# A change to a kernel

A Trainium2 kernel in raw Bass. Each change is traced through the code before it is run; then its result is given, and at the end why.

## The inputs

From the reference program:

~~~python
D_MODEL = 1024
BATCH = 1
SEQ = 256
DEPTH = 1
NORM_EPS = 1e-6
GDN_HEADS = 4
GDN_HEAD_DIM = 128
GDN_WIDTH = GDN_HEADS * GDN_HEAD_DIM
GDN_CONV = 4
GDN_CHUNK = 64
NSA_HEADS = 8
NSA_KV_GROUPS = 2
NSA_GROUP_HEADS = NSA_HEADS // NSA_KV_GROUPS
NSA_HEAD_DIM = 64
NSA_WIDTH = NSA_HEADS * NSA_HEAD_DIM
NSA_KV_WIDTH = NSA_KV_GROUPS * NSA_HEAD_DIM
CMP_BLOCK = 32
CMP_STRIDE = 16
CMP_HIDDEN = 128
SEL_BLOCK = 64
SEL_COUNT = 16
WINDOW = 512
Q_BLOCK = 128
ROPE_THETA = 500000.0
ROPE_DIM = NSA_HEAD_DIM // 4
FORCED_SCORE = 1000.0
NEG_INF = -1e30
FFN_HIDDEN = -(-8 * D_MODEL // (3 * 256)) * 256
IN_SIZES = (3 * GDN_WIDTH, GDN_WIDTH, GDN_HEADS, GDN_HEADS,
            NSA_WIDTH, NSA_KV_WIDTH, NSA_KV_WIDTH, NSA_KV_WIDTH, NSA_KV_WIDTH, NSA_KV_WIDTH, NSA_KV_WIDTH,
            3 * NSA_HEADS, D_MODEL, D_MODEL)
IN_WIDTH = 4 * GDN_WIDTH + 2 * GDN_HEADS + NSA_WIDTH + 6 * NSA_KV_WIDTH + 3 * NSA_HEADS + 2 * D_MODEL
D_MIX = D_MODEL
HEAD_DIM = 64
TOP_K = 2
def setup_inputs(seed=0):
    out = dict(first_inputs(seed))
    for name, value in second_inputs(seed + 1).items():
        if name != "x":
            out[name + "_2"] = value
    return out
def setup_inputs(seed=0):
    import zlib
    import numpy as np
    out = dict(_drawn_inputs(seed))
    spreads = {}
    factors = {'cmp_pos_k': 8.0,
     'cmp_pos_v': 5.399,
     'f_b_in_2': 2.828,
     'f_freq_2': 3.152,
     'norm2_g_2': 3.166,
     'b_group_2': 5.32,
     'b_router_2': 6.145,
     'final_g_2': 2.954}
    for name, (base, spread) in spreads.items():
        noise = np.random.default_rng([zlib.crc32(name.encode()), seed]).standard_normal(out[name].shape)
        drawn = base * np.exp(spread * noise) if base else spread * noise
        out[name] = jnp.asarray(drawn.astype(out[name].dtype))
    for name, factor in factors.items():
        out[name] = (out[name] * factor).astype(out[name].dtype)
    return out
~~~

## The kernel

This version passes the check below. Parts that the changes do not touch are left out, as marked.

~~~python
from contextlib import ExitStack
import concourse.bass as bass
from concourse import mybir
F32 = mybir.dt.float32
I32 = mybir.dt.int32
ALU = mybir.AluOpType
ACT = mybir.ActivationFunctionType
AX_X = mybir.AxisListType.X
P = 128
T = 256
NB = T // P
D = 1024
KT = D // P
H_GDN, DH_GDN = 4, 128
CHUNK = 64
N_CHUNK = T // CHUNK
QKV = 3 * H_GDN * DH_GDN
CT = QKV // P
TAPS = 4
NSA_H, NSA_G, NSA_D = 8, 2, 64
NSA_R = NSA_H // NSA_G
ROPE_HALF = NSA_D // 8
N_HEADS64 = NSA_H + 6 * NSA_G
CMP_BLOCK, CMP_STRIDE = 32, 16
# ... lines 25 to 29 left out
DH2 = 512
NHT = DH2 // P
N_EXP, N_GRP, EPG = 32, 4, 8
# ... lines 33 to 35 left out
EPS = 1e-6
NEG = -1e30
SLOTS = 6
BANK = 512
# ... lines 40 to 43 left out
(IDENT, CUM, SAME, STRICT, LEVEL0) = range(5)
# ... lines 45 to 47 left out
N_SQ = RANK + 1
C_MIX, C_FFN, C_N1, C_N2, C_MIXG = 0, 8, 16, 24, 32
C_CONV = 40
C_CONV2 = C_CONV + TAPS * CT
C_CONVB2 = C_CONV2 + 3 * CT
C_FBIAS = C_CONVB2 + CT
# ... lines 54 to 59 left out
N_COLS = C_FOLD + CAP
# ... lines 61 to 67 left out
SHARED = {
# ... lines 69 to 76 left out
    "attn_tensor": [("nq_turned", 2), ("nk_turned", 1), ("pairs_made", 1), ("hid_made", 2), ("kv_cmp_made", 1)],
    "attn_scalar": [("nq_ready", 2), ("nk_ready", 1), ("hid_ready", 2)],
    "attn_vector": [("pairs_ready", 1), ("hid_zeroed", 1), ("hid_rep_ready", 1), ("kv_cmp_ready", 1)],
# ... lines 80 to 90 stand in the diff
PLACE = {stage: (name, sum(n for _, n in stages[:i])) for name, stages in SHARED.items() for i, (stage, _) in enumerate(stages)}
def since(stage, n):
    return PLACE.get(stage, (stage, 0))[1] + n
# ... lines 94 to 101 left out
def spread(ap, axis, n):
    ap = ap.unsqueeze(axis)
    shape = list(ap.shape)
    shape[axis] = n
    return ap.broadcast_to(shape)
def two_layer_program(nc, dram, dump=None):
    with ExitStack() as ctx:
        sig = Signals(nc, ctx)
        def sb(name, *shape, dt=F32):
            return ctx.enter_context(nc.sbuf_tensor("sb_" + name, [P, *shape], dt))[:]
        ps = ctx.enter_context(nc.psum_tensor("ps", [P, 8, BANK], F32))[:]
        ring = sb("ring", SLOTS, 4096)
        squares = sb("squares", N_SQ, P)
        cols = sb("cols", N_COLS)
        rows = sb("rows", N_ROWS)
        x = sb("x", NB, D)
        hT = sb("hT", KT, T)
        stat = sb("stat", 16)
        own = sb("own", 6, 1024)
        raw = sb("raw", CT, T + TAPS - 1)
        silu_z = sb("silu_z", NB, 512)
        nsa = sb("nsa", NB, N_HEADS64, NSA_D)
        merge = sb("merge", NB, 2, D)
# ... lines 125 to 128 left out
        raw_flat = raw.rearrange("p c t -> p (c t)")
# ... lines 130 to 149 left out
        sq = lambda n: squares[:, n, :]
# ... lines 151 to 177 left out
        gatedT = ctx.enter_context(nc.sbuf_tensor("sb_gatedT", [P, 2, NB, FC // P, P], F32))[:]
# ... lines 179 to 189 left out
        nsa_flat = nsa.rearrange("p b h d -> p (b h d)")
        gatedT_flat = gatedT.rearrange("p i b f n -> p (i b f n)")
        emb, filt_in, filt_mid = gatedT_flat[0:33, 768:1024], small[0:33, 128:192], small[0:64, 192:320]
        w_route = sb("w_route", KT, N_GRP + N_EXP)
        kern = own[:, 4:6, :].rearrange("p d (b n) -> p d b n", b=NB)
        kern_abs = ring_units[:, 2:4, :].rearrange("p d (b n) -> p d b n", b=NB)
        arg, turns_, act_a = (gatedT_flat[0:64, n * T:(n + 1) * T] for n in range(3))
        filt_norm = small[:, 72:76]
        u2 = raw_flat[:, 0:CT * (T + 2)].rearrange("p (c t) -> p c t", t=T + 2)
        merge_flat = merge.rearrange("p b i n -> p (b i n)")
        m_unit = [merge_flat[:, n * 1024:(n + 1) * 1024] for n in range(4)]
        conv2 = merge_flat[:, 0:CT * T].rearrange("p (c t) -> p c t", t=T)
        zT = m_unit[1].rearrange("p (c t) -> p c t", t=T)
# ... lines 203 to 215 stand in the diff
        eq4, one_grp, eq, one1, one2, chosen = route(72, 8), route(80, 8), route(88, 64), route(152, 64), route(216, 64), route(280, 64)
        best = route(344, 2)
        ex = route(352, 10)
        shift, slot_of = route(368, 64), route(432, 64)
        vec = lambda n, w: raw_flat[:, n:n + w]
# ... lines 221 to 225 left out
        first, second = vec(1440, NB).rearrange("p (b e) -> p b e", e=1), vec(1442, NB).rearrange("p (b e) -> p b e", e=1)
# ... lines 227 to 229 left out
        xn = merge[:, :, 0, :]
# ... lines 231 to 235 left out
        zero = own[:, 3, 832:960]
        pick4 = [own[:, 4, 256 * n:256 * (n + 1)].rearrange("p (b j c) -> p b j c", b=NB, j=4) for n in range(2)]
        pickT = own[:, 4, 512:768].rearrange("p (b t) -> p b t", b=NB)
# ... lines 239 to 245 stand in the diff
            def gather(par):
                for b in range(NB):
                    for j in range(4):
# ... lines 249 to 251 left out
            def turn(bank, part):
                for c in range(2):
                    m = pe.transpose(ps[:, bank, c * P:(c + 1) * P], part[:, c * P:(c + 1) * P], ident)
# ... lines 255 to 283 left out
        def item_picks(dve, link, par):
            iota = rows[:, R_IOTA:R_IOTA + CAP]
            for b in range(NB):
# ... lines 287 to 289 left out
                at = NB + b
                dve.scalar_tensor_tensor(pick[par][:, b, :], iota, slots_of[:, at:at + 1], hit, ALU.is_equal, ALU.add)
                link(dve.tensor_scalar(other_w, iota, slots_of[:, at:at + 1], weights[:, at:at + 1], ALU.is_equal, ALU.mult))
                link(dve.tensor_tensor(hit_w, hit_w, other_w, ALU.add))
                dve.tensor_copy(pick4[par][:, b], spread(hit_w, 1, 4))
# ... lines 295 to 300 stand in the diff
                count[0] += 1
                ins.then_inc(sig(name), 1)
                eng.wait_ge(sig(name), count[0])
            return link
        stream = [("w_in", n) for n in range(11)] + [("cmp", 0), ("branch", 0), ("branch", 1), ("w_out", 0), ("w_out", 1)]
        where = {what: (n % 4, n // 4 + 1) for n, what in enumerate(stream)}
        def arrived(eng, what):
            slot, use = where[what]
            eng.wait_ge(sig(f"slot{slot}_loaded"), 16 * use)
            return ring[:, slot, :]
# ... lines 311 to 316 left out
        def _(sp):
            sp.dma_start(x, dram["x"]).then_inc(sig("x_loaded"), 16)
            sp.dma_start(squares, dram["squares"]).then_inc(sig("const_loaded"), 16)
            sp.dma_start(cols, dram["cols"]).then_inc(sig("const_loaded"), 16)
            for n, what in enumerate(stream):
                slot, use = where[what]
# ... lines 323 to 326 left out
                if kind == "w_in" and i == 6:
                    dst = dst.rearrange("p (k n) -> p k n", n=BANK)[:, :, 0:288]
                    src = dram["w_in"][i][:, :, 0:288]
                elif kind == "w_in":
                    src = dram["w_in"][i].rearrange("p k n -> p (k n)")
                elif kind == "cmp":
                    src = dram["cmp_w1"].rearrange("p v a n -> p (v a n)")
                elif kind == "branch":
                    src = dram["w_branch"][i].rearrange("p k n -> p (k n)")
                else:
                    src = dram["w_out"][i].rearrange("p k n -> p (k n)")
                sp.dma_start(dst, src).then_inc(sig(f"slot{slot}_loaded"), 16)
                if n == 1:
# ... lines 340 to 346 left out
                    sp.dma_start(w_route, dram["w_route"]).then_inc(sig("mix_const_loaded"), 16)
# ... lines 348 to 360 left out
            for name, dst in (("dft_inv", own[:, 2, :]), ("dft_time", own[:, 3, :])):
                sp.dma_start(dst, dram[name].rearrange("p a n -> p (a n)")).then_inc(sig("mix_const_loaded"), 16)
# ... lines 363 to 382 left out
            for c, slot in enumerate(IN2_SLOTS):
                if c == 3:
                    sp.wait_ge(sig("gu_made"), 2 * (N_FC - 1))
                sp.dma_start(ring[:, slot, :], dram["w_in2"][c].rearrange("p k n -> p (k n)")).then_inc(sig(f"slot{slot}_loaded"), 16)
# ... lines 387 to 394 stand in the diff
                        sp.wait_ge(sig("item_down_made"), done)
                    src = dram["w_exp"][expert].rearrange("p i n -> p (i n)")[:, n * 4096:(n + 1) * 4096] if isinstance(expert, int) \
                        else dram["w_exp"][bass.ds(expert, 1)].rearrange("e p i n -> p (e i n)")[:, n * 4096:(n + 1) * 4096]
# ... lines 398 to 405 stand in the diff
            sp.wait_ge(sig("table_ready"), since("table_ready", 1))
            sp.wait_ge(sig("item_down_made"), N_EXP)
            n_over = sp.value_load(table_i[0:1, 16:17], min_val=0, max_val=16)
            with sp.If(n_over > 0):
                with sp.Fori(0, n_over) as i:
                    sp.wait_ge(sig("over_next"), i + 1)
                    expert = sp.value_load(table_i[0:1, bass.ds(i, 1)], min_val=0, max_val=N_EXP - 1)
                    for n, slot in enumerate(ITEM_SLOTS[0]):
                        sp.dma_start(ring[:, slot, :], dram["w_exp"][bass.ds(expert, 1)].rearrange("e p i n -> p (e i n)")[:, n * 4096:(n + 1) * 4096])\
                          .then_inc(sig("over_loaded"), 16)
            sp.wait_ge(sig("out_ready"), NB)
            sp.dma_start(dram["out"], merge[:, :, 0, :]).then_inc(sig("out_stored"), 16)
            sp.wait_ge(sig("out_stored"), 16)
        @block.gpsimd
        def _(pool):
# ... lines 421 to 426 left out
            pool.memset(u2[:, :, T + 1:T + 2], 0.0).then_inc(sig("u2_padded"), 1)
        @block.tensor
        def _(pe):
            def transposes(bank, sources, signal):
                for n, s in enumerate(sources):
                    m = pe.transpose(ps[:, bank, n * P:(n + 1) * P], s, ident)
                m.then_inc(sig(signal), 1)
# ... lines 434 to 454 left out
            for c in range(3):
                w = arrived(pe, ("w_in", c)).rearrange("p (k n) -> p k n", n=BANK)
                for pr in range(2 * c, 2 * c + 2):
                    if pr >= 4:
                        pe.wait_ge(sig("qkv_out"), pr - 3)
# ... lines 460 to 476 left out
            pe.matmul(ps[:, 2, 8:16], sq(SAME), gt, start=True, stop=True).then_inc(sig("gc_ready"), 1)
# ... lines 478 to 495 left out
            for n, (src, done) in enumerate(((kT, "a_ready"), (vT, "qk_ready"))):
                pe.wait_ge(sig(done), since(done, 1))
# ... lines 498 to 504 left out
            def attention_step(t):
                if t == 0:
# ... lines 507 to 510 left out
                    for s in range(2):
                        for g in range(NSA_G):
                            for b in range(NB):
                                for l2 in range(2):
                                    at = (2 * s + g) * P + b * CHUNK
# ... lines 516 to 535 left out
                elif t == 4:
                    pe.wait_ge(sig("kv_cmp_ready"), since("kv_cmp_ready", 1))
                    pe.wait_ge(sig("nk_ready"), since("nk_ready", 1))
                    for b in range(NB):
                        for h in range(NSA_H):
                            r, g = h // NSA_G, h % NSA_G
                            gp = slice(g * NSA_D, (g + 1) * NSA_D)
                            at = (b * NSA_R + r) * CMP_STRIDE
# ... lines 544 to 742 left out
            def mix_weights(slot):
                pe.wait_ge(sig(f"slot{slot}_loaded"), 16 * (len(stream) // 4 + 1 if slot < 4 else 1))
            pe.wait_ge(sig("filter_loaded"), 64)
            for f in range(4):
                for n, (mat, b, d) in enumerate(((dft_fwd, 0, 0), (dft_fwd, 1, 0), (dft_bwd, 0, 1), (dft_bwd, 1, 1))):
                    m = pe.matmul(ps[:, f, :], mat[:, b, f * P:(f + 1) * P], kern[:, d, b, :], start=(n == 0), stop=(n == 3))
            m.then_inc(sig("kernF_made"), 1)
            for b in range(NB):
                pe.wait_ge(sig("x3_normed"), since("x3_normed", b + 1))
# ... lines 752 to 814 stand in the diff
                for half in range(2):
                    transposes(2 * b + half, [merge[:, b, 0, (4 * half + n) * P:(4 * half + n + 1) * P] for n in range(4)], "x4_turned")
            pe.wait_ge(sig("h4_ready"), since("h4_ready", 4))
            n = N_GRP + N_EXP
            for b in range(NB):
                for k in range(KT):
                    m = pe.matmul(ps[:, 4, b * n:(b + 1) * n], hT[:, k, b * P:(b + 1) * P], w_route[:, k, :], start=(k == 0), stop=(k == KT - 1))
            m.then_inc(sig("logits_made"), 1)
            pe.wait_ge(sig("chosen_ready"), since("chosen_ready", 1))
            pe.matmul(ps[:, 3, 0:32], sq(RANK), chosen[:, 0, :], start=True, stop=True)
            pe.matmul(ps[:, 3, 32:64], sq(ONES), chosen[:, 0, :], start=True, stop=False)
            pe.matmul(ps[:, 3, 32:64], sq(RANK), chosen[:, 1, :], start=False, stop=True)
            pe.matmul(ps[:, 3, 64:96], sq(ONES), chosen[:, 0, :], start=True, stop=False)
            pe.matmul(ps[:, 3, 64:96], sq(ONES), chosen[:, 1, :], start=False, stop=True).then_inc(sig("ranks_made"), 1)
# ... lines 829 to 836 left out
            def item(par, n, turn, last=False):
# ... lines 838 to 840 left out
                item_gate_up(par, ITEM_SLOTS[par]).then_inc(sig("item_gu_made"), 1)
# ... lines 842 to 853 left out
                item_down(ITEM_SLOTS[par][2]).then_inc(sig("item_down_made"), 1)
# ... lines 855 to 857 left out
                scatter(False, last).then_inc(sig("scattered"), 1)
# ... lines 859 to 865 left out
            with pe.If(n_over > 0):
                with pe.Fori(0, n_over) as i:
# ... lines 868 to 873 left out
                    item_gate_up(0, ITEM_SLOTS[0]).then_inc(sig("over_tensor"), 1)
# ... lines 875 to 877 left out
                    item_down(ITEM_SLOTS[0][2]).then_inc(sig("over_tensor"), 1)
# ... lines 879 to 881 left out
        def _(act):
            link = chain(act, "act_chain")
            def root(values, ready, n, done):
                act.wait_ge(sig(ready), since(ready, n))
                act.activation(values, values, ACT.Sqrt).then_inc(sig(done), 1)
            root(stat[:, 0:NB], "row_mean", 1, "row_root")
            act.wait_ge(sig("raw_padded"), 1)
            for pr in range(6):
                act.wait_ge(sig("qkv_projected"), pr + 1)
                act.activation(raw[:, 2 * pr:2 * pr + 2, TAPS - 1:], ps[:, 4 + pr % 4, :].rearrange("p (c t) -> p c t", t=T),
                               ACT.Copy).then_inc(sig("qkv_out"), 1)
# ... lines 893 to 895 left out
            for b in range(NB):
                columns_out(b, silu_z[:, b, :], ACT.Silu).then_inc(sig("projected_out"), 1)
# ... lines 898 to 903 left out
            for b in range(NB):
                columns_out(4 + b, flat[:, b, 512:1024], ACT.Copy).then_inc(sig("projected_out"), 1)
            for b in range(NB):
# ... lines 907 to 909 left out
                act.activation(ctl[:, b, 28:32], ps[:, 2 + b, 284:288], ACT.Copy).then_inc(sig("projected_out"), 1)
# ... lines 911 to 933 left out
            act.activation(norms, norms, ACT.Sqrt).then_inc(sig("norms_ready"), 1)
            merge_gates(12, 16)
            def attention_step(t):
                if t == 0:
# ... lines 938 to 942 left out
                    act.activation(nkT.rearrange("p s t -> p (s t)"), ps[:, 6, :], ACT.Copy).then_inc(sig("nk_ready"), 1)
# ... lines 944 to 949 left out
                elif t == 5:
                    act.wait_ge(sig("s_cmp_ready"), 1)
                    act.activation(p_cmp, p_cmp, ACT.Exp, scale=float(NSA_D) ** -0.5).then_inc(sig("exp_cmp_ready"), 1)
                elif t == 6:
                    act.wait_ge(sig("p_cmp_turned"), 1)
                    act.activation(p_cmpT.rearrange("p b t -> p (b t)"), ps[:, 7, 0:256], ACT.Copy).then_inc(sig("p_cmpT_ready"), 1)
                elif t == 9:
                    job_exp(0)
                elif t >= FIRST_TURN and (t - FIRST_TURN) % 2 == 0:
# ... lines 959 to 961 left out
                    act.activation(probsT[:, 0:n, :].rearrange("p h n -> p (h n)"), ps[:, 6:6 + n // 4, :].rearrange("p b n -> p (b n)"),
                                   ACT.Copy).then_inc(sig("probsT_ready"), 1)
# ... lines 964 to 973 left out
            for n in range(N_LEVEL):
# ... lines 975 to 977 left out
                act.activation(mid, pair(0), ACT.Copy).then_inc(sig("mid_ready"), 1)
# ... lines 979 to 982 left out
            act.activation(uu, pair(0), ACT.Copy).then_inc(sig("uw_ready"), 1)
            act.activation(wT, pair(2), ACT.Copy).then_inc(sig("uw_ready"), 1)
# ... lines 985 to 988 left out
            act.activation(o_sq, o_gdn, ACT.Square).then_inc(sig("o_squared"), 1)
# ... lines 990 to 994 left out
            act.activation(oaT.rearrange("p h (b t) -> p b h t", b=NB), pair(0), ACT.Copy).then_inc(sig("oa_ready"), 1)
# ... lines 996 to 1001 left out
            def plain_out(signal_in, signal_out):
                for n in range(4):
                    b, half = n // 2, n % 2
                    act.wait_ge(sig(signal_in), since(signal_in, n + 1))
                    act.activation(hT[:, 4 * half:4 * half + 4, b * P:(b + 1) * P],
                                   ps[:, n, :].rearrange("p (k t) -> p k t", t=P), ACT.Copy).then_inc(sig(signal_out), 1)
# ... lines 1008 to 1014 left out
            def ffn(s):
# ... lines 1016 to 1019 left out
                act.activation(gatedT[:, s.par].rearrange("p b f n -> p b (f n)"), ps[:, 2 * s.par:2 * s.par + 2, 0:FC], ACT.Copy)\
# ... lines 1021 to 1025 left out
            for src, ready, total in ((x[:, 0, :], 1, 0), (merge[:, 0, 0, :], 2, 4), (x[:, 1, :], 3, 1)):
                act.wait_ge(sig("x3_step"), ready)
                if ready > 1:
                    act.wait_ge(sig("x3_squared"), ready - 1)
# ... lines 1030 to 1064 stand in the diff
            def silu_gate():
                return act.activation(silu_g.rearrange("p (c h s) -> p c h s", c=2, h=2), by_tile(ps[:, 3, 0:256])[:, :, 0:2, :], ACT.Silu)
            def rows_part_out(n):
                act.wait_ge(sig("gathered"), n + 1)
                act.activation(rows_part, ps[:, 0, 0:256], ACT.Copy).then_inc(sig("rows_part_ready"), 1)
            def item_out(n, last=False):
                act.wait_ge(sig("item_gu_made"), n + 1)
                act.activation(gu_part, ps[:, 2, 0:256], ACT.Copy).then_inc(sig("gu_part_ready"), 1)
                if not last:
# ... lines 1074 to 1077 left out
                act.activation(down_part[:, 0:BANK], ps[:, 1, :], ACT.Copy).then_inc(sig("down_scalar"), 1)
# ... lines 1079 to 1090 left out
        def _(dve):
            link = chain(dve, "dve_chain")
            rows_scaled = [0]
            def row_scales(src, junk, ready=None):
# ... lines 1095 to 1098 left out
                dve.tensor_scalar(stat[:, 0:NB], stat[:, 0:NB], 1.0 / D, EPS, ALU.mult, ALU.add).then_inc(sig("row_mean"), 1)
# ... lines 1100 to 1112 left out
            for b in range(NB):
                dve.tensor_scalar(merge[:, b, 0, :], x[:, b, :], stat[:, b:b + 1], None, ALU.mult).then_inc(sig("x_normed"), 1)
# ... lines 1115 to 1117 left out
            for k in range(TAPS):
                for ct in range(CT):
                    tap = cols[:, C_CONV + k * CT + ct:C_CONV + k * CT + ct + 1]
                    src = raw[:, ct, k:k + T]
# ... lines 1122 to 1287 left out
            for c in range(N_CHUNK):
# ... lines 1289 to 1297 left out
                if c < N_CHUNK - 1:
# ... lines 1299 to 1301 left out
                    for h in range(H_GDN):
# ... lines 1303 to 1305 left out
                        else:
                            last = exp_gc[:, b, h, r.stop - 1:r.stop]
# ... lines 1308 to 1314 left out
            dve.tensor_scalar(o_ss, o_ss, 1.0 / DH_GDN, EPS, ALU.mult, ALU.add).then_inc(sig("o_mean"), 1)
# ... lines 1316 to 1320 left out
            dve.tensor_tensor(o_gdn, o_gdn, silu_z.rearrange("p b (h n) -> p b h n", h=H_GDN), ALU.mult).then_inc(sig("o_normed"), 1)
# ... lines 1322 to 1327 left out
            for b in range(NB):
                dve.wait_ge(sig("branch_made"), NB + b + 1)
                link(dve.tensor_tensor(merge[:, b, 1, :], merge[:, b, 1, :], halves(4 * b + 2), ALU.mult))
                dve.tensor_tensor(merge[:, b, 0, :], merge[:, b, 0, :], merge[:, b, 1, :], ALU.add).then_inc(sig("merged"), 1)
# ... lines 1332 to 1353 left out
            for b in range(NB):
                dve.tensor_scalar(merge[:, b, 0, :], x[:, b, :], stat[:, b:b + 1], None, ALU.mult).then_inc(sig("x2_normed"), 1)
            dve.wait_ge(sig("filter_turned"), since("filter_turned", 1))
            dve.reciprocal(filt_norm, ps[:, 3, 0:NHT]).then_inc(sig("filt_norm_ready"), 1)
# ... lines 1358 to 1368 left out
            for b in range(NB):
                dve.tensor_tensor(x[:, b, :], x[:, b, :], halves(4 + 2 * b), ALU.add).then_inc(sig("x3_step"), 1)
                dve.wait_ge(sig("x3_step"), 2 * b + 1)
                dve.tensor_tensor(merge[:, b, 0, :], x[:, b, :], rows[:, R_FIN1:R_FIN1 + D], ALU.mult).then_inc(sig("x3_step"), 1)
# ... lines 1373 to 1375 left out
            root1, root2, scale = stat[:, 0:NB], stat[:, 4:4 + NB], stat[:, 8:8 + NB]
            dve.tensor_scalar(root1, root1, 1.0 / D, EPS, ALU.mult, ALU.add).then_inc(sig("row_mean"), 1)
            rows_scaled[0] += 1
            dve.wait_ge(sig("row_root"), rows_scaled[0])
            link(dve.reciprocal(root1, root1))
            link(dve.tensor_tensor(root2, root2, root1, ALU.mult))
            link(dve.scalar_tensor_tensor(root2, root2, 1.0 / D, root1, ALU.mult, ALU.mult))
            dve.tensor_scalar(root2, root2, EPS, None, ALU.add).then_inc(sig("row_mean"), 1)
            rows_scaled[0] += 1
            dve.wait_ge(sig("row_root"), rows_scaled[0])
            link(dve.reciprocal(root2, root2))
            link(dve.tensor_tensor(scale, root1, root2, ALU.mult))
# ... lines 1388 to 1404 stand in the diff
            link(dve.tensor_tensor(prodF[:, re, :], zF[:, re, :], kernF[:, re, :], ALU.mult))
            link(dve.tensor_tensor(prodF[:, re, :], prodF[:, re, :], cross, ALU.subtract))
            dve.tensor_tensor(cross, zF[:, im, :], kernF[:, re, :], ALU.mult)
            link(dve.tensor_tensor(prodF[:, im, :], zF[:, re, :], kernF[:, im, :], ALU.mult))
# ... lines 1409 to 1432 stand in the diff
            link(ins)
            row_scales(x, merge[:, 0, 1, :])
            for b in range(NB):
                dve.tensor_scalar(merge[:, b, 0, :], x[:, b, :], stat[:, b:b + 1], None, ALU.mult).then_inc(sig("x4_normed"), 1)
# ... lines 1437 to 1510 left out
            def item_vector(par, n, picks=True, last=False):
# ... lines 1512 to 1517 left out
                dve.tensor_copy(down_part[:, BANK:], ps[:, 2, :]).then_inc(sig("down_vector"), 1)
# ... lines 1519 to 1572 left out
def _constants(np):
    i = np.arange(P)
    sq = np.zeros((N_SQ, P, P), np.float32)
    same = i[:, None] // CHUNK == i[None, :] // CHUNK
    sq[IDENT] = np.eye(P)
    sq[CUM] = same & (i[:, None] <= i[None, :])
    sq[SAME] = same
    sq[STRICT] = same & (i[:, None] < i[None, :])
# ... lines 1581 to 1583 left out
    sq[ONES] = 1
# ... lines 1585 to 1588 left out
        sq[DFT_C, s, s] = np.cos(ang)
        sq[DFT_S, s, s] = -np.sin(ang)
    sq[CAUSAL] = np.where(i[None, :] <= i[:, None], 0, NEG)
    sq[RANK] = i[:, None] < i[None, :]
# ... lines 1593 to 1603 left out
    both = np.concatenate([np.cos(wt), np.sin(wt)], 1) / np.sqrt(T * NSA_D)
# ... lines 1605 to 1622 left out
    add = np.where(vis > 0, 0, NEG)
# ... lines 1624 to 1626 left out
def _layout(np, x):
    f = lambda n: np.asarray(x[n], np.float32)
    feat = lambda v: v.reshape(-1, P).T
    tiles = lambda w: w.reshape(w.shape[0] // P, P, w.shape[1]).transpose(1, 0, 2)
# ... lines 1631 to 1634 left out
    cols = np.concatenate([w[:, :a], w[:, a + ctl:kv], w[:, kv:kv + 3 * NSA_H], w[:, a:a + ctl],
# ... lines 1636 to 1673 left out
def kernel(**inputs):
# ... lines 1675 to 1679 left out
    dram = {k: nc.dram_tensor(k, a.shape, F32, kind="ExternalInput").ap() for k, a in arrays.items()}
    dram["out"] = nc.dram_tensor("out", (P, NB, D), F32, kind="ExternalOutput").ap()
# ... lines 1682 to 1684 left out
~~~

## The check

Each version is built for the chip and then run in the instruction-level simulator with its race detector on. The run must end, and the outputs must be finite and agree with the reference within bounds. A version can fail by a data race, a semaphore race, a deadlock, NaN or inf, wrong values, a read of memory that it has not written, or a refusal by the build. The simulator fills memory that was never written with NaN and refuses most reads of bytes that still belong to an earlier tile. The race detector takes semaphore waits and drains, with what follows from them, as order. Queue order serves between TensorE's matmuls and transposes, except in the row-tile case below; on another engine it does not order a compute instruction's write after an earlier compute instruction's read, whatever the distance. It also counts as data races, when nothing orders them, two engines on one PSUM bank and 32-partition quadrant, reads included; two matmuls from different row tiles of one tiling mode into one bank and quadrant; and two Pool instructions in which different Q7 cores both read or both write the same 16 partitions, the cores being counted from each operand's start partition. A wait on an engine's compute instruction covers its earlier compute instructions. Most reads of SBUF or PSUM bytes last written under another tensor's name are refused, padding included.

## Change 1, to the kernel above

~~~diff
--- before.py
+++ after.py
@@ -80,11 +80,12 @@
     "filter_tensor": [("filt_layer", 3), ("filt_out_made", 1), ("filter_turned", 1), ("kernF_made", 1)],
     "filter_scalar": [("filt_sin", 3), ("kern_abs_ready", 1), ("kernF_ready", 1)],
     "filter_vector": [("arg_ready", 3), ("kern_ready", 1), ("filt_norm_ready", 1)],
-    "mix_tensor": [("four_projected", 2), ("four1_made", 4), ("z_turned", 2), ("four2_made", 1), ("zF_made", 4),
-        ("conv_made", 1), ("y_summed", 1), ("out2_made", 1)],
-    "mix_scalar": [("four_ready", 2), ("four1_ready", 4), ("z_tok_ready", 2), ("y_fo_ready", 1), ("zF_ready", 4),
-        ("y_squared", 2), ("y_root", 1)],
-    "mix_vector": [("z_ready", 1), ("prod_ready", 1), ("y_hy_ready", 1), ("y_mean", 1), ("y_ready2", 2)],
+    "mix_tensor": [("four_projected", 2), ("four1_made", 4), ("four2_made", 1), ("fo_summed", 1), ("z_turned", 2),
+        ("zF_made", 4), ("conv_made", 1), ("hy_summed", 1), ("out2_made", 1)],
+    "mix_scalar": [("four_ready", 2), ("four1_ready", 4), ("y_fo_ready", 1), ("fo_squared", 1), ("fo_root", 1),
+        ("z_tok_ready", 2), ("zF_ready", 4), ("hy_squared", 1), ("hy_root", 2)],
+    "mix_vector": [("z_ready", 1), ("fo_mean", 1), ("fo_normed", 1), ("prod_ready", 1), ("y_hy_ready", 1), ("hy_mean", 2),
+        ("hy_normed", 2)],
     "route_tensor": [("logits_made", 1), ("ranks_made", 1)],
     "route_vector": [("zero_ready", 1), ("chosen_ready", 1), ("ex_ready", 1), ("table_ready", 1)],
 }
@@ -203,13 +204,13 @@
         z_tok = m_unit[3].rearrange("p (b n) -> p b n", b=NB)
         u_four = silu_z
         four1 = nsa_flat[:, 0:2048].rearrange("p (c n) -> p c n", n=2 * T)
-        zF = raw_flat[:, 0:2048].rearrange("p (f n) -> p f n", n=DH2)
+        zF = nsa_flat[:, 0:2048].rearrange("p (f n) -> p f n", n=DH2)
         prodF = hT.rearrange("p k t -> p (k t)").rearrange("p (f n) -> p f n", n=DH2)
         cross = gatedT.rearrange("p i b f n -> p (i b f n)").rearrange("p (f n) -> p f n", n=DH2)
         y_hy = own[:, 1, :].rearrange("p (c t) -> p c t", t=T)
-        y_fo = raw_flat[:, 2048:3072].rearrange("p (c t) -> p c t", t=T)
-        y_sq = [m_unit[2], m_unit[3]]
-        y_rs = merge_flat[:, 2048:4096]
+        y_fo = silu_z.rearrange("p b n -> p (b n)").rearrange("p (c t) -> p c t", t=T)
+        y_sq_hy, y_sq_fo = m_unit[2], m_unit[3]
+        root_hy, root_fo = m_unit[3], gatedT_flat
         route = lambda n, w: raw_flat[:, n:n + w].rearrange("p (b e) -> p b e", b=NB)
         logits = route(0, 72)
         l_grp, l_exp = logits[:, :, 0:N_GRP], logits[:, :, N_GRP:]
@@ -239,7 +240,7 @@
         silu_g = own[:, 4, 768:896]
         actT = own[:, 4, 896:1024].rearrange("p (f c) -> p f c", c=CAP)
         by_tile = lambda turned: turned.rearrange("p (c j s) -> p c j s", c=2, j=4)
-        ITEM_SLOTS = ((3, 4, 5), (0, 1, 2))
+        ITEM_SLOTS = ((3, 4, 5), (1, 0, 2))
         def item_steps(pe):
             def group(j):
                 return slice(CAP * j, CAP * (j + 1))
@@ -295,6 +296,7 @@
             return dve.tensor_scalar(slots_of, slots_of, -float(CAP), None, ALU.add)
         block = ctx.enter_context(nc.Block())
         IN2_SLOTS, OUT2_SLOTS = (3, 4, 5, 1), (0, 2)
+        HYENA_PAIRS = (2, 3, 4, 5, 0, 1)
         def chain(eng, name):
             count = [0]
             def link(ins):
@@ -387,8 +389,10 @@
             for half, slot in enumerate(OUT2_SLOTS):
                 sp.wait_ge(sig("gu_made" if half == 0 else "down_made"), 2 * N_FC if half == 0 else N_FC)
                 sp.dma_start(ring[:, slot, :], dram["w_out2"][half].rearrange("p k n -> p (k n)")).then_inc(sig(f"slot{slot}_loaded"), 16)
-            def load_item(par, expert, done=None):
+            def load_item(par, expert, done=None, first=False):
                 for n, slot in enumerate(ITEM_SLOTS[par]):
+                    if first and n == 1:
+                        sp.wait_ge(sig("out2_made"), since("out2_made", 1))
                     if done is not None and n == 0:
                         sp.wait_ge(sig("item_gu_made"), done)
                     if done is not None and n == 2:
@@ -398,8 +402,7 @@
                     sp.dma_start(ring[:, slot, :], src).then_inc(sig(f"item{par}_{n}_loaded"), 16)
             sp.wait_ge(sig("u2_projected"), 6)
             load_item(0, 0)
-            sp.wait_ge(sig("out2_made"), since("out2_made", 1))
-            load_item(1, 1)
+            load_item(1, 1, first=True)
             with sp.Fori(0, N_EXP // 2 - 1) as i:
                 for par in range(2):
                     load_item(par, 2 * i + par + 2, 2 * i + par + 1)
@@ -752,63 +755,87 @@
                 for half in range(2):
                     transposes(4 + 2 * b + half, [merge[:, b, 1, (4 * half + n) * P:(4 * half + n + 1) * P] for n in range(4)], "x3_turned")
             pe.wait_ge(sig("h3_ready"), since("h3_ready", 4))
-            for c in range(3):
-                mix_weights(IN2_SLOTS[c])
-                w = ring[:, IN2_SLOTS[c], :].rearrange("p (k n) -> p k n", n=BANK)
-                for pr in range(2 * c, 2 * c + 2):
-                    if pr >= 4:
-                        pe.wait_ge(sig("u2_out"), pr - 3)
-                    for ct in (2 * pr, 2 * pr + 1):
-                        for k in range(KT):
-                            m = pe.matmul(ps[:, 4 + pr % 4, (ct % 2) * T:(ct % 2 + 1) * T],
-                                          w[:, k, (ct % 4) * P:(ct % 4 + 1) * P], hT[:, k, :],
-                                          start=(k == 0), stop=(k == KT - 1))
-                    m.then_inc(sig("u2_projected"), 1)
-            mix_weights(IN2_SLOTS[3])
-            w = ring[:, IN2_SLOTS[3], :].rearrange("p (k n) -> p k n", n=BANK)
-            for b in range(NB):
-                for k in range(KT):
-                    m = pe.matmul(ps[:, b, :], hT[:, k, b * P:(b + 1) * P], w[:, k, :], start=(k == 0), stop=(k == KT - 1))
-                m.then_inc(sig("four_projected"), 1)
+            def project_fourier():
+                mix_weights(IN2_SLOTS[3])
+                w = ring[:, IN2_SLOTS[3], :].rearrange("p (k n) -> p k n", n=BANK)
+                for b in range(NB):
+                    for k in range(KT):
+                        m = pe.matmul(ps[:, b, :], hT[:, k, b * P:(b + 1) * P], w[:, k, :], start=(k == 0), stop=(k == KT - 1))
+                    m.then_inc(sig("four_projected"), 1)
+            def project_hyena(n):
+                pr = HYENA_PAIRS[n]
+                slot = IN2_SLOTS[pr // 2]
+                mix_weights(slot)
+                w = ring[:, slot, :].rearrange("p (k n) -> p k n", n=BANK)
+                if n >= 4:
+                    pe.wait_ge(sig("u2_out"), n - 3)
+                for i in range(2):
+                    ct = 2 * pr + i
+                    for k in range(KT):
+                        m = pe.matmul(ps[:, 4 + n % 4, i * T:(i + 1) * T], w[:, k, (ct % 4) * P:(ct % 4 + 1) * P], hT[:, k, :],
+                                      start=(k == 0), stop=(k == KT - 1))
+                m.then_inc(sig("u2_projected"), 1)
+            def project_mixed(banks, tiles, src, first, last):
+                for b, half in banks:
+                    mix_weights(OUT2_SLOTS[half])
+                    w = ring[:, OUT2_SLOTS[half], :].rearrange("p (k n) -> p k n", n=BANK)
+                    for k in tiles:
+                        m = pe.matmul(ps[:, 4 + 2 * b + half, :], src[:, k % NHT, b * P:(b + 1) * P], w[:, k, :],
+                                      start=first and k == tiles[0], stop=last and k == tiles[-1], skip_group_check=True)
+                return m
+            pe.wait_ge(sig("kernF_ready"), since("kernF_ready", 1))
+            project_fourier()
+            project_hyena(0)
+            project_hyena(1)
+            pe.wait_ge(sig("mix_const_loaded"), 48)
             pe.wait_ge(sig("four_ready"), since("four_ready", NB))
             for ct in range(NHT):
                 for b in range(NB):
                     m = pe.matmul(ps[:, ct, :], u_four[:, b, ct * P:(ct + 1) * P], dft_time[:, b, :], start=(b == 0), stop=(b == NB - 1))
                 m.then_inc(sig("four1_made"), 1)
-            pe.wait_ge(sig("z_ready"), since("z_ready", 1))
-            for b in range(NB):
-                transposes(4 + b, [zT[:, ct, b * P:(b + 1) * P] for ct in range(NHT)], "z_turned")
+            project_hyena(2)
+            project_hyena(3)
             pe.wait_ge(sig("four1_ready"), since("four1_ready", NHT))
             for ct in range(NHT):
-                at = ps[:, 6 + ct // 2, (ct % 2) * T:(ct % 2 + 1) * T]
+                at = ps[:, ct // 2, (ct % 2) * T:(ct % 2 + 1) * T]
                 pe.matmul(at, sq(DFT_C), four1[:, ct, 0:T], start=True, stop=False)
                 m = pe.matmul(at, sq(DFT_S), four1[:, ct, T:2 * T], start=False, stop=True)
             m.then_inc(sig("four2_made"), 1)
+            project_hyena(4)
+            pe.wait_ge(sig("fo_squared"), since("fo_squared", 1))
+            for half in range(2):
+                m = pe.matmul(ps[:, 2 + half, :], sq(SAME), y_sq_fo[:, half * BANK:(half + 1) * BANK], start=True, stop=True)
+            m.then_inc(sig("fo_summed"), 1)
+            project_hyena(5)
+            pe.wait_ge(sig("z_ready"), since("z_ready", 1))
+            pe.wait_ge(sig("u2_out"), 4)
+            for b in range(NB):
+                transposes(6 + b, [zT[:, ct, b * P:(b + 1) * P] for ct in range(NHT)], "z_turned")
             pe.wait_ge(sig("z_tok_ready"), since("z_tok_ready", NB))
+            pe.wait_ge(sig("fo_mean"), since("fo_mean", 1))
             for f in range(4):
                 for b in range(NB):
                     m = pe.matmul(ps[:, f, :], dft_fwd[:, b, f * P:(f + 1) * P], z_tok[:, b, :], start=(b == 0), stop=(b == NB - 1))
                 m.then_inc(sig("zF_made"), 1)
+            pe.wait_ge(sig("u2_out"), 6)
+            pe.wait_ge(sig("fo_normed"), since("fo_normed", 1))
+            project_mixed([(0, 0), (0, 1)], range(NHT, KT), y_fo, True, False)
             pe.wait_ge(sig("prod_ready"), since("prod_ready", 1))
             for ct in range(NHT):
                 for f in range(4):
-                    m = pe.matmul(ps[:, 4 + ct // 2, (ct % 2) * T:(ct % 2 + 1) * T], prodF[:, f, ct * P:(ct + 1) * P],
+                    m = pe.matmul(ps[:, ct // 2, (ct % 2) * T:(ct % 2 + 1) * T], prodF[:, f, ct * P:(ct + 1) * P],
                                   dft_inv[:, f, :], start=(f == 0), stop=(f == 3))
             m.then_inc(sig("conv_made"), 1)
+            project_mixed([(1, 0)], range(NHT, KT), y_fo, True, False)
+            pe.wait_ge(sig("hy_squared"), since("hy_squared", 1))
+            for half in range(2):
+                m = pe.matmul(ps[:, 2 + half, :], sq(SAME), y_sq_hy[:, half * BANK:(half + 1) * BANK], start=True, stop=True)
+            m.then_inc(sig("hy_summed"), 1)
+            project_mixed([(1, 1)], range(NHT, KT), y_fo, True, False)
+            every = [(b, half) for b in range(NB) for half in range(2)]
             for n in range(2):
-                pe.wait_ge(sig("y_squared"), since("y_squared", n + 1))
-                for half in range(2):
-                    m = pe.matmul(ps[:, 2 * n + half, :], sq(SAME), y_sq[n][:, half * BANK:(half + 1) * BANK], start=True, stop=True)
-            m.then_inc(sig("y_summed"), 1)
-            pe.wait_ge(sig("y_ready2"), since("y_ready2", 2))
-            for half in range(2):
-                mix_weights(OUT2_SLOTS[half])
-                w = ring[:, OUT2_SLOTS[half], :].rearrange("p (k n) -> p k n", n=BANK)
-                for b in range(NB):
-                    for k in range(KT):
-                        src = y_hy if k < NHT else y_fo
-                        m = pe.matmul(ps[:, 4 + 2 * b + half, :], src[:, k % NHT, b * P:(b + 1) * P], w[:, k, :],
-                                      start=(k == 0), stop=(k == KT - 1))
+                pe.wait_ge(sig("hy_normed"), since("hy_normed", n + 1))
+                m = project_mixed(every, range(2 * n, 2 * n + 2), y_hy, False, n == 1)
             m.then_inc(sig("out2_made"), 1)
             for b in range(NB):
                 pe.wait_ge(sig("x4_normed"), since("x4_normed", b + 1))
@@ -1030,35 +1057,46 @@
                 act.activation(hT_flat[:, 0:1024], src, ACT.Square, accum_out=stat[:, total:total + 1]).then_inc(sig("x3_squared"), 1)
             root(stat[:, 0:NB], "row_mean", 3, "row_root")
             root(stat[:, 4:4 + NB], "row_mean", 4, "row_root")
-            for b in range(NB):
-                act.activation(x[:, b, :], merge[:, b, 0, :], ACT.Copy, scale=stat[:, b:b + 1]).then_inc(sig("x3_ready"), 1)
             act.wait_ge(sig("kernF_made"), since("kernF_made", 1))
             act.activation(kernF.rearrange("p f n -> p (f n)"), ps[:, 0:4, :].rearrange("p f n -> p (f n)"), ACT.Copy).then_inc(sig("kernF_ready"), 1)
+            for b in range(NB):
+                act.activation(x[:, b, :], merge[:, b, 0, :], ACT.Copy, scale=stat[:, b:b + 1]).then_inc(sig("x3_ready"), 1)
             act.wait_ge(sig("u2_padded"), 1)
-            for pr in range(6):
-                act.wait_ge(sig("u2_projected"), pr + 1)
-                act.activation(u2[:, 2 * pr:2 * pr + 2, 1:T + 1], ps[:, 4 + pr % 4, :].rearrange("p (c t) -> p c t", t=T),
+            def hyena_out(n):
+                pr = HYENA_PAIRS[n]
+                act.wait_ge(sig("u2_projected"), n + 1)
+                act.activation(u2[:, 2 * pr:2 * pr + 2, 1:T + 1], ps[:, 4 + n % 4, :].rearrange("p (c t) -> p c t", t=T),
                                ACT.Copy).then_inc(sig("u2_out"), 1)
             for b in range(NB):
                 act.wait_ge(sig("four_projected"), since("four_projected", b + 1))
                 act.activation(u_four[:, b, :], ps[:, b, :], ACT.Copy).then_inc(sig("four_ready"), 1)
+            hyena_out(0)
+            hyena_out(1)
             for ct in range(NHT):
                 act.wait_ge(sig("four1_made"), since("four1_made", ct + 1))
                 act.activation(four1[:, ct, :], ps[:, ct, :], ACT.Copy).then_inc(sig("four1_ready"), 1)
+            hyena_out(2)
+            hyena_out(3)
+            act.wait_ge(sig("four2_made"), since("four2_made", 1))
+            act.activation(y_fo, ps[:, 0:2, :].rearrange("p b (c t) -> p (b c) t", t=T), ACT.Copy).then_inc(sig("y_fo_ready"), 1)
+            act.wait_ge(sig("y_fo_ready"), since("y_fo_ready", 1))
+            act.activation(y_sq_fo, y_fo.rearrange("p c t -> p (c t)"), ACT.Square).then_inc(sig("fo_squared"), 1)
+            hyena_out(4)
+            act.wait_ge(sig("fo_mean"), since("fo_mean", 1))
+            act.activation(root_fo, root_fo, ACT.Sqrt).then_inc(sig("fo_root"), 1)
+            hyena_out(5)
             for b in range(NB):
                 act.wait_ge(sig("z_turned"), since("z_turned", b + 1))
-                act.activation(z_tok[:, b, :], ps[:, 4 + b, :], ACT.Copy).then_inc(sig("z_tok_ready"), 1)
-            act.wait_ge(sig("four2_made"), since("four2_made", 1))
-            act.activation(y_fo, ps[:, 6:8, :].rearrange("p b (c t) -> p (b c) t", t=T), ACT.Copy).then_inc(sig("y_fo_ready"), 1)
+                act.activation(z_tok[:, b, :], ps[:, 6 + b, :], ACT.Copy).then_inc(sig("z_tok_ready"), 1)
             for f in range(4):
                 act.wait_ge(sig("zF_made"), since("zF_made", f + 1))
                 act.activation(zF[:, f, :], ps[:, f, :], ACT.Copy).then_inc(sig("zF_ready"), 1)
-            act.wait_ge(sig("y_fo_ready"), since("y_fo_ready", 1))
-            act.activation(y_sq[1], y_fo.rearrange("p c t -> p (c t)"), ACT.Square)
             act.wait_ge(sig("y_hy_ready"), since("y_hy_ready", 1))
-            act.activation(y_sq[0], y_hy.rearrange("p c t -> p (c t)"), ACT.Square).then_inc(sig("y_squared"), 2)
-            act.wait_ge(sig("y_mean"), since("y_mean", 1))
-            act.activation(y_rs, y_rs, ACT.Sqrt).then_inc(sig("y_root"), 1)
+            act.activation(y_sq_hy, y_hy.rearrange("p c t -> p (c t)"), ACT.Square).then_inc(sig("hy_squared"), 1)
+            for n in range(2):
+                part = root_hy[:, n * BANK:(n + 1) * BANK]
+                act.wait_ge(sig("hy_mean"), since("hy_mean", n + 1))
+                act.activation(part, part, ACT.Sqrt).then_inc(sig("hy_root"), 1)
             root(stat[:, 0:NB], "row_mean", 5, "row_root")
             act.wait_ge(sig("ex_ready"), since("ex_ready", 1))
             act.activation(ex, ex, ACT.Exp).then_inc(sig("ex_out"), 1)
@@ -1388,17 +1426,37 @@
             for b in range(NB):
                 dve.tensor_scalar(merge[:, b, 1, :], merge[:, b, 0, :], scale[:, b:b + 1], None, ALU.mult).then_inc(sig("x3_normed"), 1)
             turned_out(4, "x3_turned", "h3_ready", C_N1)
+            def short_conv(first, n):
+                for k in range(3):
+                    for ct in range(first, first + n):
+                        tap = cols[:, C_CONV2 + k * CT + ct:C_CONV2 + k * CT + ct + 1]
+                        if k == 0:
+                            ins = dve.tensor_scalar(conv2[:, ct, :], u2[:, ct, 0:T], tap, cols[:, C_CONVB2 + ct:C_CONVB2 + ct + 1],
+                                                    ALU.mult, ALU.add)
+                        else:
+                            ins = dve.scalar_tensor_tensor(conv2[:, ct, :], u2[:, ct, k:k + T], tap, conv2[:, ct, :], ALU.mult, ALU.add)
+                    link(ins)
+            def head_norms(y, part, gains):
+                link(dve.reciprocal(part, part))
+                for ct in range(y.shape[1]):
+                    ins = dve.scalar_tensor_tensor(y[:, ct, :], y[:, ct, :], cols[:, gains + ct:gains + ct + 1], part[:, ct * T:(ct + 1) * T],
+                                                   ALU.mult, ALU.mult)
+                return ins
+            dve.wait_ge(sig("u2_out"), 2)
+            short_conv(NHT, NHT)
+            dve.wait_ge(sig("u2_out"), 4)
+            short_conv(2 * NHT, NHT)
+            dve.tensor_tensor(zT, zT, conv2[:, 2 * NHT:3 * NHT, :], ALU.mult).then_inc(sig("z_ready"), 1)
+            dve.wait_ge(sig("fo_summed"), since("fo_summed", 1))
+            dve.tensor_scalar(root_fo, ps[:, 2:4, :].rearrange("p f n -> p (f n)"), 1.0 / NSA_D, EPS, ALU.mult, ALU.add).then_inc(sig("fo_mean"), 1)
+            dve.wait_ge(sig("fo_root"), since("fo_root", 1))
+            head_norms(y_fo, root_fo, C_MIXG + NHT).then_inc(sig("fo_normed"), 1)
             dve.wait_ge(sig("u2_out"), 6)
-            for k in range(3):
-                for ct in range(CT):
-                    tap = cols[:, C_CONV2 + k * CT + ct:C_CONV2 + k * CT + ct + 1]
-                    if k == 0:
-                        ins = dve.tensor_scalar(conv2[:, ct, :], u2[:, ct, 0:T], tap, cols[:, C_CONVB2 + ct:C_CONVB2 + ct + 1],
-                                                ALU.mult, ALU.add)
-                    else:
-                        ins = dve.scalar_tensor_tensor(conv2[:, ct, :], u2[:, ct, k:k + T], tap, conv2[:, ct, :], ALU.mult, ALU.add)
-                link(ins)
-            dve.tensor_tensor(zT, zT, conv2[:, 2 * NHT:3 * NHT, :], ALU.mult).then_inc(sig("z_ready"), 1)
+            short_conv(0, NHT)
+            dve.wait_ge(sig("z_turned"), since("z_turned", 2))
+            for ct in range(NHT):
+                ins = dve.tensor_scalar(zT[:, ct, :], zT[:, ct, :], cols[:, C_FBIAS + ct:C_FBIAS + ct + 1], None, ALU.mult)
+            link(ins)
             dve.wait_ge(sig("zF_ready"), since("zF_ready", 4))
             re, im = slice(0, 2), slice(2, 4)
             dve.tensor_tensor(cross, zF[:, im, :], kernF[:, im, :], ALU.mult)
@@ -1409,24 +1467,18 @@
             dve.tensor_tensor(prodF[:, im, :], prodF[:, im, :], cross, ALU.add).then_inc(sig("prod_ready"), 1)
             dve.wait_ge(sig("conv_made"), since("conv_made", 1))
             for ct in range(NHT):
-                ins = dve.tensor_scalar(y_hy[:, ct, :], ps[:, 4 + ct // 2, (ct % 2) * T:(ct % 2 + 1) * T], filt_norm[:, ct:ct + 1],
-                                        None, ALU.mult)
-            link(ins)
-            for ct in range(NHT):
-                ins = dve.scalar_tensor_tensor(y_hy[:, ct, :], zT[:, ct, :], cols[:, C_FBIAS + ct:C_FBIAS + ct + 1], y_hy[:, ct, :],
-                                               ALU.mult, ALU.add)
+                ins = dve.scalar_tensor_tensor(y_hy[:, ct, :], ps[:, ct // 2, (ct % 2) * T:(ct % 2 + 1) * T], filt_norm[:, ct:ct + 1],
+                                               zT[:, ct, :], ALU.mult, ALU.add)
             link(ins)
             dve.tensor_tensor(y_hy, y_hy, conv2[:, 0:NHT, :], ALU.mult).then_inc(sig("y_hy_ready"), 1)
-            dve.wait_ge(sig("y_summed"), since("y_summed", 1))
-            dve.tensor_scalar(y_rs, ps[:, 0:4, :].rearrange("p f n -> p (f n)"), 1.0 / NSA_D, EPS, ALU.mult, ALU.add).then_inc(sig("y_mean"), 1)
-            dve.wait_ge(sig("y_root"), since("y_root", 1))
-            link(dve.reciprocal(y_rs, y_rs))
-            for n, y in enumerate((y_hy, y_fo)):
-                for ct in range(NHT):
-                    gain = cols[:, C_MIXG + n * NHT + ct:C_MIXG + n * NHT + ct + 1]
-                    ins = dve.scalar_tensor_tensor(y[:, ct, :], y[:, ct, :], gain, y_rs[:, (n * NHT + ct) * T:(n * NHT + ct + 1) * T],
-                                                   ALU.mult, ALU.mult)
-                ins.then_inc(sig("y_ready2"), 1)
+            dve.wait_ge(sig("hy_summed"), since("hy_summed", 1))
+            for n in range(2):
+                part = root_hy[:, n * BANK:(n + 1) * BANK]
+                dve.tensor_scalar(part, ps[:, 2 + n, :], 1.0 / NSA_D, EPS, ALU.mult, ALU.add).then_inc(sig("hy_mean"), 1)
+            for n in range(2):
+                dve.wait_ge(sig("hy_root"), since("hy_root", n + 1))
+                head_norms(y_hy[:, 2 * n:2 * n + 2], root_hy[:, n * BANK:(n + 1) * BANK], C_MIXG + 2 * n).then_inc(sig("hy_normed"), 1)
+            dve.wait_ge(sig("x3_ready"), NB)
             dve.wait_ge(sig("out2_made"), since("out2_made", 1))
             for b in range(NB):
                 ins = dve.tensor_tensor(x[:, b, :], x[:, b, :], halves(4 + 2 * b), ALU.add)
~~~

### Trace

1. Hunks in order.
 - Stage tables: `mix_tensor`, `mix_scalar`, `mix_vector` get new orders and counts.
 - Buffers: `zF` moves to `nsa_flat`, `y_fo` to `silu_z`. `y_sq_hy` is unit 2 of merge, `y_sq_fo` and `root_hy` unit 3, `root_fo` gatedT.
 - `ITEM_SLOTS[1]` becomes (1, 0, 2); `HYENA_PAIRS` is added.
 - SP: slot 1 is loaded before `out2_made`, slots 0 and 2 after it.
 - TensorE: Fourier first, hyena pairs interleaved, output projection split over banks 4 to 7.
 - ScalarE: `kernF` copied earlier, evacuations reordered, two root paths.
 - VectorE: convolution in thirds, bias product earlier, norms split, a wait on `x3_ready`.

2. Shared counts.
 - TensorE issues four_projected 2, four1 4, four2 1, fo_summed 1, z_turned 2, zF 4, conv 1, hy_summed 1, out2 1. That is the listed order.
 - ScalarE issues 2, 4, 1, 1, 1, 2, 4, 1, 2, from four_ready to hy_root, as listed.
 - VectorE issues z, fo_mean, fo_normed, prod, y_hy, hy_mean twice, hy_normed twice, as listed.
 - So each `since` value names its own increment.

3. Can the engines wait in a ring?
 - TensorE needs `kernF_ready`. ScalarE gives it after the row roots, whose means VectorE issues before `x3_normed`.
 - Pairs n=0 to 3 need no `u2_out`; n=4 needs 1, n=5 needs 2. ScalarE gives u2_out 1 and 2 right after `four_ready`.
 - VectorE reaches `z_ready` on u2_out 4, then waits for `fo_summed`. TensorE gives that after `fo_squared`, which needs only four2.
 - ScalarE waits for `fo_mean` between u2_out 5 and 6. Neither `fo_summed` nor `z_ready` needs u2_out 6.
 - TensorE asks for u2_out 6 only after zF. No ring forms.

4. Banks 0 to 3.
 - Fourier writes 0 and 1 after `kernF_ready`. four1 writes 0 to 3 after `four_ready` 2; four2 writes 0 and 1 after `four1_ready` 4; the sums go to 2 and 3.
 - zF overwrites all four. Banks 0 and 1 were read before `fo_squared`, already waited for; 2 and 3 are covered by `fo_mean`.
 - conv reuses 0 and 1 after `prod_ready`, which follows `zF_ready` 4. The hyena sums take 2 and 3 under the same cover.

5. Banks 4 to 7.
 - Pairs use 4, 5, 6, 7, 4, 5. The first four follow `h3_ready` 4. n=4 waits for bank 4's reader and n=5 for bank 5's.
 - Transposes take 6 and 7 after u2_out 4.
 - `project_mixed` takes 4 and 5 after u2_out 6, and 6 and 7 after `z_tok_ready` 2. Each access is ordered by bank, which the Trainium skill's PSUM page asks for.

6. Does the split accumulation lose its partial sum? Each bank starts at k=4 with `start` true, running k=4..7 from `y_fo` tiles 0..3. Then k=0,1 and k=2,3 come with `start` false, and stop falls at k=3. The PSUM page says `first_mm` clears bits in its own bank and written quadrants only. The conv and sum groups between are in banks 0 to 3, so the bits in 4 to 7 stay set. All eight tiles are added.

7. Weights.
 - n=0 has pr=2 and slot `IN2_SLOTS[1]`, ct 4 and 5, columns 0 and 128. The middle n=3 has pr=5, slot 5, ct 10 and 11. The last n=5 has pr=1, slot 3, ct 2 and 3.
 - ScalarE uses the same pr for the destination.
 - Slot 1 is reloaded after `u2_projected` 6; its last reader `project_fourier` precedes pair 0 on TensorE.
 - Slots 0 and 2 wait for `out2_made`. Item loads use the index n within `ITEM_SLOTS`, so their signals follow the permutation.

8. `mix_const_loaded` at 48: the printed increments are `w_route`, `dft_inv` and `dft_time`, three times 16. Omitted load lines could add another, but nothing printed does.

9. Merge units.
 - VectorE writes conv2 tiles 4..7 over unit 1 after TensorE's x3 transposes, waited for through `turned_out`. Tiles 8..11 cover unit 2, which ScalarE read for `x3_ready`, before any `u2_out`. Tiles 0..3 cover unit 0 likewise.
 - Unit 3 holds y_sq_fo, then z_tok, then root_hy. z_tok is written after `z_turned`, behind TensorE's fo sums; root_hy after `hy_summed`, behind its zF reads.
 - y_sq_hy overwrites unit 2 after `y_hy_ready`, behind VectorE's z product.

10. Moved buffers.
 - `u2` spans 12·258 = 3096 words of raw. Old zF and y_fo would now hit unread tiles 0..3; the moved ones do not.
 - zF overwrites four1 after `zF_made`, behind TensorE's four2 reads. y_fo overwrites u_four after `four2_made`.
 - VectorE scales y_fo in place after `fo_summed`, which follows ScalarE's Square. TensorE reads it after `fo_normed`.

11. Does VectorE's `cross` write race its own earlier reads of `root_fo` in the same gatedT? Queue order gives nothing here. After `head_norms`, `short_conv(0, NHT)` issues instructions whose link increments are waited for, and such a wait covers the earlier norms. The suspicion closes. prodF overwrites hT after `zF_ready` 4, which follows pair 5's reads.

12. The new in-place `zT` product waits for `z_turned` 2 and is linked. conv then computes ps·filt_norm + zT, with one PSUM input, equal to the former value. The z product was complete long before, through the root path's links.

13. Norms. Widths are 1024 for fo and 512 for each hy half. Gains start at C_MIXG+4 for y_fo, and C_MIXG and C_MIXG+2 for y_hy, matching old positions. Reciprocals are linked before use. VectorE overwrites y_hy after `hy_summed`, behind ScalarE's Square.

14. `x3_ready` at NB=2 matches two printed increments. The x write was already covered through `u2_out`. `kernF` is copied after `kernF_made` as before; its address is left out, but fourier and VectorE still use it after the copy.

15. Weighing: no fault is found in order, counts, banks or arithmetic. The riskiest new access is the `cross` write over `root_fo`, closed by `link(ins)` in `short_conv(0, NHT)`. Remaining doubt lies in omitted users of nsa, silu_z and the constant loads. The forecast is a pass.

Verdict before the run: it passes the check (chance of passing: 85 in 100).

### Result

The version passed the check.

## Why change 1 passed

A near version failed with a data race:

~~~text
PsumBankConflict: PSUM bank conflict (core 0): PE WRITE(ps) and the earlier Activation READ(ps) both use PSUM bank 0, partitions 0-31, and nothing orders them: the earlier instruction is Activation instruction #149 and engine PE is only synchronized with Activation instructions through #146.
Prior Instruction I-2450 : ACT Activation wait:S[filter_tensor]>=6 out=[dt.float32@sb_own_set+4096:[[6144, 128], [1, 2048]]] in=[dt.float32@ps_set:[[4096, 128], [1, 2048]], 0, 1, 0] func=ActivationFunctionType.Copy  update:S[filter_scalar]++1
[cut]
~~~

From that version to this one:

~~~diff
--- before.py
+++ after.py
@@ -784,9 +784,9 @@
                                       start=first and k == tiles[0], stop=last and k == tiles[-1], skip_group_check=True)
                 return m
+            pe.wait_ge(sig("kernF_ready"), since("kernF_ready", 1))
             project_fourier()
             project_hyena(0)
             project_hyena(1)
             pe.wait_ge(sig("mix_const_loaded"), 48)
-            pe.wait_ge(sig("kernF_ready"), since("kernF_ready", 1))
             pe.wait_ge(sig("four_ready"), since("four_ready", NB))
             for ct in range(NHT):
@@ -1058,8 +1058,8 @@
             root(stat[:, 0:NB], "row_mean", 3, "row_root")
             root(stat[:, 4:4 + NB], "row_mean", 4, "row_root")
-            for b in range(NB):
-                act.activation(x[:, b, :], merge[:, b, 0, :], ACT.Copy, scale=stat[:, b:b + 1]).then_inc(sig("x3_ready"), 1)
             act.wait_ge(sig("kernF_made"), since("kernF_made", 1))
             act.activation(kernF.rearrange("p f n -> p (f n)"), ps[:, 0:4, :].rearrange("p f n -> p (f n)"), ACT.Copy).then_inc(sig("kernF_ready"), 1)
+            for b in range(NB):
+                act.activation(x[:, b, :], merge[:, b, 0, :], ACT.Copy, scale=stat[:, b:b + 1]).then_inc(sig("x3_ready"), 1)
             act.wait_ge(sig("u2_padded"), 1)
             def hyena_out(n):
~~~

The easiest place to break is PSUM banks 0 and 1 as the mixer starts. ScalarE copies `kernF` out of `ps[:, 0:4, :]`, and `project_fourier()` writes `ps[:, b, :]` for b = 0 and 1.

In the old kernel the Fourier projection came after all hyena pairs. Pairs 4 and 5 waited for `u2_out`, which ScalarE issues after the `kernF` copy, so those waits covered the read. With Fourier first, they no longer precede it.

Now `pe.wait_ge(sig("kernF_ready"), since("kernF_ready", 1))` stands before `project_fourier()`. The near version had it after `project_hyena(1)`. Its message names a PE write to bank 0 against the Activation read that waits for `S[filter_tensor]>=6`, the `kernF` copy (3+1+1+1 = 6). That copy is Activation #149, while PE was synchronized only through #146.

Moving the copy ahead of the two `x3_ready` activations does not order it by itself; it only lets the signal come earlier. That version alone was not run.

The deciding rule, that two engines on one bank and quadrant need an order, is in the message and in the Trainium skill's PSUM page. That page measured such overlaps on trn2 as collision errors. This near version was not run on a chip.

The trace in hindsight. The forecast was right. Step 4 decided it: "Fourier writes 0 and 1 after `kernF_ready`", the wait the near version had too late. Step 15 ranked the `cross` write as riskiest instead.

Step 3 is false in "which needs only four2": the Square also sits behind `hyena_out(2)` and `hyena_out(3)`, so `u2_projected` 4. TensorE issues those pairs first, so no ring forms.

Step 10 is false in "Old zF and y_fo would now hit unread tiles 0..3": old `zF`, words 0 to 2047, does overlap them, but old `y_fo`, words 2048 to 3071, falls in tiles 7 to 11 of 258 words.

The pass settles, for the simulator, step 8's doubt over left-out constant loads and step 15's over unseen users of `nsa` and `silu_z`. Step 14 left the address of `kernF` open. It is also false where it says that "fourier" uses `kernF`: `project_fourier` reads `hT` and the weights, and it waits for `kernF_ready` only because it overwrites PSUM banks that the copy reads. In the printed code VectorE is the reader of `kernF`.

To carry over. When matmuls are moved earlier on TensorE, list the waits that used to precede them and check that the last reader of each PSUM bank they write, on another engine, is still waited for before the first write.
